# A change to a kernel

A Trainium2 kernel in raw Bass. Each change is traced through the code before it is run; then its result is given, and at the end why.

## The inputs

From the reference program:

~~~python
D_MODEL = 1024
BATCH = 1
SEQ = 512
DEPTH = 1
MIX_WIDTH = D_MODEL
MOBA_WIDTH = MIX_WIDTH // 2
MOBA_HEAD_DIM = 64
MOBA_HEADS = MOBA_WIDTH // MOBA_HEAD_DIM
MOBA_BLOCK = 256
MOBA_TOPK = 3
QUERY_CHUNK = 128
GDN_WIDTH = MIX_WIDTH - MOBA_WIDTH
GDN_HEAD_DIM = 128
GDN_HEADS = GDN_WIDTH // GDN_HEAD_DIM
GDN_CONV = 4
GDN_CHUNK = 64
IN_SPLITS = (MOBA_WIDTH,) * 4 + (GDN_WIDTH,) * 4 + (GDN_HEADS, GDN_HEADS)
IN_WIDTH = sum(IN_SPLITS)
RMS_EPS = 1e-6
NEG_INF = -1e30
CHUNK = 64
EPS = 1e-6
LRU_WIDTH = D_MODEL
LRU_HEADS = 8
LRU_HEAD_DIM = LRU_WIDTH // LRU_HEADS
LRU_CONV = 4
LRU_C = 8.0
CONV_WIDTH = D_MODEL
CONV_GROUPS = 8
CONV_K = 3
N_BRANCHES = 2
IN_COLS = 2 * LRU_WIDTH + 3 * CONV_WIDTH + N_BRANCHES * D_MODEL
PEER_HEADS = 8
PEER_NKEYS = 128
PEER_N = PEER_NKEYS * PEER_NKEYS
PEER_DKEY = 256
PEER_HALF = PEER_DKEY // 2
PEER_TOPK = 16
PEER_BLOCK = 128
_drawn_inputs = setup_inputs
def setup_inputs(seed=0):
    out = dict(first_inputs(seed))
    for name, value in second_inputs(seed + 1).items():
        if name != "x":
            out[name + "_2"] = value
    return out
def setup_inputs(seed=0):
    import zlib
    import numpy as np
    out = dict(_drawn_inputs(seed))
    spreads = {}
    factors = {'norm1_g_2': 2.831,
     'conv_a_b_2': 15.427,
     'b_a_2': 64.0,
     'b_x_2': 64.0,
     'norm2_g_2': 26.392,
     'final_g_2': 8.077}
    for name, (base, spread) in spreads.items():
        noise = np.random.default_rng([zlib.crc32(name.encode()), seed]).standard_normal(out[name].shape)
        drawn = base * np.exp(spread * noise) if base else spread * noise
        out[name] = __import__('jax').numpy.asarray(drawn.astype(out[name].dtype))
    for name, factor in factors.items():
        out[name] = (out[name] * factor).astype(out[name].dtype)
    return out
~~~

## The kernel

This version passes the check below. Parts that the changes do not touch are left out, as marked.

~~~python
from contextlib import ExitStack
from itertools import groupby
import concourse.bass as bass
from concourse import mybir
F32 = mybir.dt.float32
F32R = mybir.dt.float32r
BF16 = mybir.dt.bfloat16
U32 = mybir.dt.uint32
ALU = mybir.AluOpType
ACT = mybir.ActivationFunctionType
AX_X = mybir.AxisListType.X
P = 128
T = 512
TT = T // P
D = 1024
DC = D // P
# ... lines 17 to 22 left out
Z_FROM = 24
DP0 = 12
G_HEADS = 4
G_CONV = 4
BA = 2 * G_HEADS
LEVELS = 7
SEC = 256
L_HEADS = 8
PEER_HEADS, NKEYS, TOPK = 8, 128, 16
EXPERT_TILES = NKEYS
EARLY = 24
DENSE = T - P
LAST = TT - 1
SLOTS = 5
GROUPS = 2 * PEER_HEADS
COLS, _at = {}, 0
for _name, _n in (("norm_pre", 8), ("norm1", 8), ("norm2", 8), ("conv", 48), ("conv_a", 32),
                  ("conv_a_b", 8), ("b_a", 8), ("b_x", 8), ("conv_b", 24), ("lam", 8)):
    COLS[_name] = (_at, _n)
# ... lines 42 to 44 left out
class Chain:
    def __init__(self, eng, sem, i=None, per=0, done=0):
        self.eng, self.sem, self.i, self.per, self.n, self.done = eng, sem, i, per, 0, done
    def value(self):
        return self.done + self.n if self.i is None else self.i * self.per + (self.done + self.n)
    def add(self, ins):
        self.n += 1
        ins.then_inc(self.sem, 1)
    def wait(self):
        self.eng.wait_ge(self.sem, self.value())
    def __call__(self, ins):
        self.add(ins)
        self.wait()
    def end(self):
        assert self.i is None or self.n == self.per, (self.n, self.per)
def after(count):
    return count + 1
class Kit:
    def __init__(self, nc, ctx):
        self.nc, self.ctx, self.used, self.over = nc, ctx, [], []
    def sb(self, name, shape, dt=F32, ctx=None, side=None):
        return (ctx or self.ctx).enter_context(self.nc.sbuf_tensor(name, shape, dt, side=side))
    def sem(self, name):
        self.used.append(self.nc.alloc_semaphore(name=name))
        return self.used[-1]
    def credit(self):
        engines = (self.nc.sync, self.nc.scalar, self.nc.vector, self.nc.tensor)
        for n, sem in enumerate(self.used):
# ... lines 73 to 76 left out
        for _, group in groupby(enumerate(self.over), lambda at: at[1].num - at[0]):
            nums = [sem.num for _, sem in group]
            self.nc.gpsimd.sem_clear(range(nums[0], nums[-1] + 1))
        for sem in self.over:
# ... lines 81 to 83 left out
        self.over, self.used = self.over + self.used, []
    def sems(self, name, n):
        return [self.sem(f"{name}{i}") for i in range(n)]
def refined_rsqrt(chain, dve, out, root, square_sum, tmp, scale):
    chain(dve.tensor_scalar(square_sum, square_sum, scale, EPS, ALU.mult, ALU.add))
    chain(dve.reciprocal(out, root))
    chain(dve.tensor_tensor(tmp, out, out, ALU.mult))
    chain(dve.tensor_tensor(tmp, tmp, square_sum, ALU.mult))
# ... lines 92 to 99 stand in the diff
        k, stat = self.k, self.stat
        for t in range(TT):
            if x_in is not None:
                act.wait_ge(x_in[t], 16)
            act.activation(self.xs[t], k.xh[:, t, :], ACT.Square, accum_out=stat[:, t:t + 1]).then_inc(self.sq, 1)
        act.wait_ge(self.sq, TT)
        act.activation(stat[:, TT:2 * TT], stat[:, 0:TT], ACT.Sqrt, scale=1.0 / D, bias=k.eps[:, 0:1]).then_inc(self.root, 1)
# ... lines 107 to 119 stand in the diff
            dve.tensor_scalar(self.xs[t], k.xh[:, t, :], stat[:, 2 * TT + t:2 * TT + t + 1], None, ALU.mult
                              ).then_inc(self.scaled, 1)
    def lows(self, dve):
        k = self.k
        hi, lo = self.out
        for c in range(DC):
            dve.wait_ge(self.his, c + 1)
            dve.scalar_tensor_tensor(out=lo[:, c, :], in0=k.ps[c][:, :], scalar=k.cols[:, self.w0 + c:self.w0 + c + 1],
                                     in1=hi[:, c, :].bitcast(F32), op0=ALU.mult, op1=ALU.subtract).then_inc(self.los, 1)
    def tensor(self, pe):
        k = self.k
        for t in range(TT):
            pe.wait_ge(self.scaled, t + 1)
            for c in range(DC):
                mm = pe.transpose(k.ps[c][:, t * P:(t + 1) * P], self.xs[t][:, c * P:(c + 1) * P], k.ident[:, :])
                if t == TT - 1:
# ... lines 136 to 141 stand in the diff
    w_dram = io["w_in"][0].rearrange("(c p) n -> p c n", p=P)
    w0, n_ch = COLS["conv"][0], 3 * G_HEADS
    per, sections = SEC // P, 2
# ... lines 145 to 147 left out
    with ExitStack() as st:
        raw = [k.sb(f"p_raw{b}", [P, DC, SEC], ctx=st) for b in range(sections)]
        whi = [k.sb(f"p_whi{b}", [P, DC, SEC], F32R, ctx=st) for b in range(sections)]
        wlo = [k.sb(f"p_wlo{b}", [P, DC, SEC], F32R, ctx=st) for b in range(sections)]
# ... lines 152 to 154 left out
        bias = k.sb("p_bias", [P, 2, G_HEADS], ctx=st)
        z = k.sb("p_z", [P, 3, TT, G_HEADS], ctx=st)
        acc, sq, root = ([k.sb(f"p_{n}{b}", [P, T], ctx=st) for b in range(2)] for n in ("acc", "sq", "root"))
        raw_in, w_hi, w_lo = (k.sems(f"p_{n}", sections) for n in ("raw_in", "w_hi", "w_lo"))
        product, kept = k.sems("p_product", step), k.sems("p_kept", step)
        acc_done, silu_done, squared, summed, rooted, unit = (
            k.sems(f"p_{n}", 2) for n in ("acc_done", "silu_done", "squared", "summed", "rooted", "unit"))
        vec, w8_split, w8_product, ba_kept, bias_in, z_made, z_act, decay_rate, gates_done, masks = (
            k.sem(f"p_{n}") for n in ("vec", "w8_split", "w8_product", "ba_kept", "bias_in", "z_made", "z_act",
                                      "decay_rate", "gates_done", "masks"))
# ... lines 165 to 172 left out
        stat = k.sb("p_stat", [P, 4 * TT], ctx=st)
        rows = [k.sb(f"rows{n}", [P, P], ctx=st) for n in range(2)]
# ... lines 175 to 179 left out
        rows_in, other_rows_in, w8_in, ident_zero, ident_done, row_made, values_set, rows_turned, cols_done = (
            k.sem(n) for n in ("rows_in", "other_rows_in", "w8_in", "ident_zero", "ident_done", "row_made", "values_set", "rows_turned", "cols_done"))
# ... lines 182 to 192 left out
        norm = NormAndTurn(nc, k, "p_norm", src, "norm_pre", [late[:, t, :] for t in range(TT)], stat)
# ... lines 194 to 294 left out
                def high(i, b):
                    act.wait_ge(raw_in[b], after(i * 16 + 16))
                    act.activation(whi[b][:, :, :], raw[b][:, :, :], ACT.Copy).then_inc(w_hi[b], 1)
# ... lines 298 to 366 left out
                def low(i, b):
                    dve.wait_ge(w_hi[b], after(i + 1))
                    dve.tensor_tensor(wlo[b][:, :, :], raw[b][:, :, :], whi[b][:, :, :].bitcast(F32),
                                      ALU.subtract).then_inc(w_lo[b], 1)
# ... lines 371 to 437 left out
    hi, lo = xt
# ... lines 439 to 443 left out
        whi, wlo = ([k.sb(f"a_{n}{b}", [P, DC, P], F32R, ctx=st) for b in range(2)] for n in ("whi", "wlo"))
        raw_in, w_hi, w_lo = (k.sems(f"a_{n}", 2) for n in ("raw_in", "w_hi", "w_lo"))
# ... lines 446 to 454 left out
        stat = k.sb("a_stat", [P, 4, 4 * TT], ctx=st)
# ... lines 456 to 462 left out
        pair_ready, scored, logits_made, max_neg, exped, turned, kept_t, weighted, normed, vec = (
            k.sem(f"a_{n}") for n in ("pair_ready", "scored", "logits_made", "max_neg", "exped", "turned", "kept_t",
                                      "weighted", "normed", "vec"))
# ... lines 466 to 496 left out
                def turn(i, n):
                    p, b, qt = steps[n]
                    pe.wait_ge(exped, after(i * n_steps + n + 1))
                    pe.wait_ge(kept_t, before(i, n, 2))
                    for kt in range(qt + 1):
                        mm = pe.transpose(k.ps[2 + n % 2][:, kt * P:(kt + 1) * P], probs[:, n % 3, kt * P:(kt + 1) * P], k.ident[:, :])
                    mm.then_inc(turned, 1)
# ... lines 504 to 554 left out
                def low(j):
                    dve.wait_ge(w_hi[j % 2], after(j // 2 + 1))
                    dve.tensor_tensor(wlo[j % 2][:, :, :], raw[j % 2][:, :, :], whi[j % 2][:, :, :].bitcast(F32), ALU.subtract
                                      ).then_inc(w_lo[j % 2], 1)
# ... lines 559 to 590 left out
                def high(j):
                    if j >= 2:
                        act.wait_ge(raw_in[j % 2], after(j // 2 * 16))
                        act.wait_ge(z_product, after(j - 1))
                    act.activation(whi[j % 2][:, :, :], raw[j % 2][:, :, :], ACT.Copy).then_inc(w_hi[j % 2], 1)
# ... lines 596 to 615 left out
def delta_prepare(nc, k, qkv, gates, kept):
    beta, g = gates
    H = G_HEADS
    heads = lambda ap: ap.rearrange("p (h n) -> p h n", h=H)
    with ExitStack() as st:
        two = lambda name: [k.sb(f"d_{name}{a}", [P, H, P], ctx=st) for a in range(2)]
        qst, kst, vst, dec, at, m, mt, x, tmp = (two(n) for n in ("q", "k", "v", "dec", "at", "m", "mt", "x", "tmp"))
# ... lines 623 to 631 left out
        with nc.Block() as block:
# ... lines 633 to 730 left out
            def _(pe):
                with pe.Fori(0, TT // 2) as i:
# ... lines 733 to 769 left out
                    for lv in range(1, LEVELS):
# ... lines 771 to 777 left out
                        for a in range(2):
# ... lines 779 to 784 left out
                            for h in range(H):
                                if lv < last:
# ... lines 787 to 793 stand in the diff
    o = mixed[:, :, half:D]
    heads = lambda ap: ap.rearrange("p (h n) -> p h n", h=H)
    order = (4, 5, 0, 1, 2, 3)
    with ExitStack() as st:
        late_w = [[k.sb(f"o1_{n}{c}", [P, D], F32R, ctx=st) for n in ("whi", "wlo")] for c in range(2, DC)]
        S = k.sb("s_S", [P, H, P], ctx=st)
# ... lines 800 to 802 left out
        stat = k.sb("m_stat", [P, 4, TT * H], ctx=st)
        norm_w = k.sb("m_norm_w", [P, 1], ctx=st)
        m32 = k.sb("m_m32", [P, 4, T], ctx=st)
# ... lines 806 to 809 left out
        raw = [*(flat(x_raw[:, n, :, :]) for n in range(5)), last_raw[:, :], *(flat(x_raw[:, n, :, :]) for n in range(5, 7))]
        first_w = [[k.sb(f"o1_{n}{c}", [P, D], F32R, ctx=st) for n in ("whi", "wlo")] for c in range(2)]
# ... lines 812 to 828 stand in the diff
        k.begin()
        with nc.Block() as block:
            @block.sync
            def _(sp):
                for c in range(6):
                    sp.dma_start(raw[c], io["w_out"][0, c * P:(c + 1) * P, :]).then_inc(raw_in[c], 16)
# ... lines 835 to 846 left out
            def _(pe):
# ... lines 848 to 906 left out
                def part(c, n):
                    t, f = n // 2, slice(n % 2 * T, n % 2 * T + T)
                    for x, w in ((hi, whi), (hi, wlo), (lo, whi)):
                        mm = pe.matmul(k.ps[n][:, :], x[:, c, t * P:(t + 1) * P], w[c][:, f],
                                       start=(c == 0 and x is hi and w is whi), stop=(c == DC - 1 and x is lo))
                    if c == DC - 1:
                        mm.then_inc(closed, 1)
# ... lines 914 to 927 left out
                pe.wait_ge(s["w_lo"], DC)
                for n in range(2 * LAST):
                    for c in (6, 7):
                        part(c, n)
                pe.wait_ge(s["m32_d"], 4)
# ... lines 933 to 938 stand in the diff
                    dve.wait_ge(s["sq_done"], t + 1)
                    dve.tensor_reduce(stat[:, 0, t * H:(t + 1) * H], sq[:, t, :, :], AX_X, ALU.add).then_inc(s["summed"], 1)
                dve.memset(S[:, :, :], 0.0).then_inc(s_done, 1)
                dve.tensor_scalar(neg[:, :, :], kept["rates"][:, :, 0, :], -1.0, None, ALU.mult).then_inc(neg_done, 1)
# ... lines 943 to 979 left out
                        dve.tensor_scalar(v, v, stat[:, 2, t * H + h:t * H + h + 1], None, ALU.mult).then_inc(s["scaled"], 1)
                dve.wait_ge(s["w_in"], 16)
                dve.wait_ge(s["lo_done"], 4)
                def gate(c):
                    dve.wait_ge(s["turned_d"], c - 3)
                    dve.wait_ge(s["silu_d"], c - 3)
                    dve.scalar_tensor_tensor(out=m32[:, c % 4, :], in0=k.ps[6 + c % 2][:, :], scalar=norm_w[:, 0:1],
                                             in1=z_proj[:, c, :], op0=ALU.mult, op1=ALU.mult).then_inc(s["m32_d"], 1)
                def low(c):
                    dve.wait_ge(s["hi_d"], c - 3)
                    dve.tensor_tensor(lo[:, c, :], m32[:, c % 4, :], hi[:, c, :].bitcast(F32), ALU.subtract).then_inc(s["lo_d"], 1)
                for c in (4, 6):
                    gate(c)
                    gate(c + 1)
                    low(c)
# ... lines 995 to 1001 stand in the diff
                    dve.wait_ge(post_rooted, t + 1)
                    refined_rsqrt(chain, dve, inverse, root, square_sum, tmp, 1.0 / D)
                    for n in range(2 * t, 2 * t + 2):
                        f = slice(n % 2 * T, n % 2 * T + T)
                        if n >= 2:
                            dve.wait_ge(total, n - 1)
                        dve.scalar_tensor_tensor(out=normed[n % 2], in0=k.ps[n][:, :], scalar=inverse,
# ... lines 1009 to 1014 stand in the diff
                    pool.wait_ge(s["copied"], c + 1)
                    pool.wait_ge(s["silu_a"], c + 1)
                    pool.tensor_tensor(m32[:, c % 4, :], m32[:, c % 4, :], z_proj[:, c, :], ALU.mult).then_inc(s["m32_done"], 1)
                def low(c):
                    pool.wait_ge(s["hi_done"], c + 1)
                    pool.tensor_tensor(lo[:, c, :], m32[:, c % 4, :], hi[:, c, :].bitcast(F32), ALU.subtract).then_inc(s["lo_done"], 1)
# ... lines 1021 to 1024 left out
                    pool.tensor_tensor(wlo[c], raw[c], whi[c].bitcast(F32), ALU.subtract).then_inc(s["w_lo"], 1)
# ... lines 1026 to 1036 left out
            def _(act):
# ... lines 1038 to 1045 left out
                def high(c):
                    act.wait_ge(s["m32_done"], c + 1)
                    act.activation(hi[:, c, :], m32[:, c % 4, :], ACT.Copy).then_inc(s["hi_done"], 1)
# ... lines 1049 to 1089 left out
                act.wait_ge(s["summed"], TT)
                act.activation(stat[:, 1, :], stat[:, 0, :], ACT.Sqrt, scale=1.0 / P, bias=k.eps[:, 0:1]).then_inc(s["rooted"], 1)
                for c in range(4, DC):
# ... lines 1093 to 1103 stand in the diff
                        if n >= 2:
                            act.wait_ge(half_squared, n - 1)
                        act.activation(junk[n % 2], k.ps[n][:, :], ACT.Square,
                                       accum_out=halves[:, t, n % 2:n % 2 + 1]).then_inc(half_squared, 1)
# ... lines 1108 to 1127 stand in the diff
            def _(sp):
                for c in range(2, DC):
# ... lines 1130 to 1176 stand in the diff
def mixers(nc, k, io, src, out, raw, split_to, out_raw):
    hi, lo = src
# ... lines 1179 to 1181 left out
    with ExitStack() as st:
        whi, wlo = split_to
        w_gate = k.sb("x_w_gate", [P, 2, P], ctx=st)
        work = k.sb("x_work", [P, 15, T], ctx=st)
        xc, r, ig, tau, den, e, a, mult, h, ge, vb, cv, yb, sa, sb_ = (work[:, n, :] for n in range(15))
        rate = k.sb("x_rate", [P, 4, L_HEADS], ctx=st)
        raw_in, w_hi, w_lo, product = (k.sems(f"x_{n}", 7) for n in ("raw_in", "w_hi", "w_lo", "product"))
        names = ("gate_in", "rate_act", "rate_done", "xc_done", "r_ready", "i_ready", "r_done", "i_done", "tau_done",
                 "sqrt_in", "mult_done", "vb_kept", "ge_done", "sa_done", "sb_done", "m_done", "hi_done", "lo_done", "vec", "cv_done", "bb_done", "out_hi")
        s = {n: k.sem(f"x_{n}") for n in names}
        lam0, nl = COLS["lam"]
        col = lambda name, i, j=0, per=L_HEADS: k.cols[:, bass.ds(i + (COLS[name][0] + j * per), 1)]
# ... lines 1194 to 1201 stand in the diff
                def load(i, first):
                    for n in range(7):
                        if not first:
                            sp.wait_ge(w_lo[n], after(i))
                            sp.dma_start(raw[n][:, :, :], w_dram[:, :, bass.ds(i * P + W_COLUMNS[n] * D, P)]).then_inc(raw_in[n], 16)
# ... lines 1207 to 1219 left out
            def _(dve):
                def split(i, n, first=False):
                    if not first:
                        dve.wait_ge(raw_in[n], after(i * 16))
                        dve.wait_ge(product[n], after(i))
# ... lines 1225 to 1231 stand in the diff
                    split(0, n, True)
                order = Chain(dve, s["rate_done"], done=1)
# ... lines 1234 to 1319 left out
            def _(pe):
# ... lines 1321 to 1329 left out
                def sections(i, first=False):
# ... lines 1331 to 1344 left out
                    section(i, GA)
                    pe.wait_ge(s["sa_done"], after(i))
# ... lines 1347 to 1353 stand in the diff
            @block.scalar
            def _(act):
                act.activation(rate[:, 3, :], k.cols[:, lam0:lam0 + nl], ACT.Abs).then_inc(s["rate_act"], 1)
                act.wait_ge(s["rate_act"], after(1))
                act.activation(rate[:, 0, :], rate[:, 3, :], ACT.Exp, scale=-1.0).then_inc(s["rate_act"], 1)
                norm.highs(act)
                act.wait_ge(s["rate_done"], after(4 + 1 + 2 * (ATANH_TERMS - 2) + 5))
                with act.Fori(0, L_HEADS) as i:
# ... lines 1362 to 1371 left out
                    act.activation(mult[:, :], den[:, :], ACT.Sqrt, scale=-1.0).then_inc(s["mult_done"], 1)
# ... lines 1373 to 1375 left out
                    act.activation(sa[:, :], k.ps[5][:, :], ACT.Sigmoid).then_inc(s["sa_done"], 1)
                    act.wait_ge(product[MB], after(i + 1))
# ... lines 1378 to 1384 stand in the diff
    w_dram = io["peer_wq_2"][0].rearrange("(c p) n -> p c n", p=P)
    steps = 4
    per = GROUPS // steps
    heads = H // steps
    sections = 2 * steps
# ... lines 1390 to 1397 stand in the diff
        rest = k.sb("k_rest", [P, TT * per, NKEYS], ctx=st)
        top = k.sb("k_top", [P, TT * per, K], ctx=st)
# ... lines 1400 to 1405 left out
        total = k.sb("k_total", [P, 2, steps, pairs], ctx=st)
        pos = k.sb("k_pos", [P, pairs, K], U32, ctx=st)
        part = k.sb("k_part", [P, 2, pairs, K], U32, ctx=st)
# ... lines 1409 to 1424 left out
        raw_in, w_hi, w_lo = k.sems("k_raw_in", 2), k.sems("k_w_hi", 4), k.sems("k_w_lo", 4)
# ... lines 1426 to 1431 left out
        def low(eng, sec):
            b = sec % 4
            eng.wait_ge(w_hi[b], after(sec // 4 + 1))
            eng.tensor_tensor(wlo[b][:, :, :], raw[sec % 2][:, :, :], whi[b][:, :, :].bitcast(F32), ALU.subtract
                              ).then_inc(w_lo[b], 1)
# ... lines 1437 to 1444 stand in the diff
                for sec in range(sections):
                    if sec >= 2:
                        sp.wait_ge(w_lo[(sec - 2) % 4], after((sec - 2) // 4 + 1))
                        sp.dma_start(raw[sec % 2][:, :, :], w_dram[:, :, sec * SEC:(sec + 1) * SEC]).then_inc(raw_in[sec % 2], 16)
                    if sec == 1:
                        sp.dma_start(sc[1][:, :, :], keys).then_inc(s["keys_in"], 16)
                        sp.dma_start(residual, k.xh[:, :, :]).then_inc(s["residual_out"], 16)
# ... lines 1452 to 1474 left out
            def _(pe):
# ... lines 1476 to 1486 left out
                def scores(i, n):
                    pe.wait_ge(q_kept[n], after(i + 1))
                    for t in range(TT):
# ... lines 1490 to 1496 stand in the diff
                for g in range(GROUPS):
                    mm = pe.transpose(k.ps[4 + g // 4][:, g % 4 * P:(g % 4 + 1) * P], sc[1][:, g, :], k.ident[:, :])
                    if g % 4 == 3:
                        mm.then_inc(s["keys_turned"], 1)
                def turn(e):
                    if e >= EARLY:
                        return
                    pe.wait_ge(u_in[e % 2], after(16 * (e // 2 + 1)))
                    if e:
                        pe.wait_ge(u_copied, after(4 * e))
                    for c in range(DC):
                        mm = pe.transpose(k.ps[c // 4][:, c % 4 * P:(c % 4 + 1) * P], u_raw[e % 2][:, c * P:(c + 1) * P],
                                          k.ident[:, :])
                    mm.then_inc(u_turned, 1)
# ... lines 1511 to 1544 left out
            def _(act):
                def high(sec):
                    b = sec % 4
                    if sec >= 2:
                        act.wait_ge(raw_in[sec % 2], after(16 * (sec // 2)))
                    if sec >= 4:
                        act.wait_ge(product[2 * (sec % 2) + 1], after(sec // 2 - 1))
                    act.activation(whi[b][:, :, :], raw[sec % 2][:, :, :], ACT.Copy).then_inc(w_hi[b], 1)
                def copy(e):
# ... lines 1554 to 1558 left out
                    else:
                        act.wait_ge(w_lo[3], after(2))
                    if e >= 4:
                        act.wait_ge(u_product, after(e - 3))
                    for f in range(2):
# ... lines 1564 to 1570 stand in the diff
                    act.wait_ge(s["keys_turned"], after(n + 1))
                    act.activation(kt[:, 4 * n:4 * n + 4, :].rearrange("p g n -> p (g n)"), k.ps[4 + n][:, :], ACT.Copy
# ... lines 1573 to 1608 left out
            def _(pool):
                for sec in range(4, sections):
                    low(pool, sec)
                for e in range(EARLY):
                    pool.wait_ge(u_copied, after(4 * (e + 1)))
                    pool.tensor_tensor(u_lo[e % 4], u_turn[e % 2], u_hi[e % 4].bitcast(F32), ALU.subtract).then_inc(u_low, 1)
# ... lines 1615 to 1627 stand in the diff
                for i in range(steps):
# ... lines 1629 to 1704 left out
                dve.tensor_copy(by_step(rows["weight"][:, :]), of_last(2)).then_inc(rows_done, 1)
# ... lines 1706 to 1714 left out
PER = 4
TOK_TILE = 4
# ... lines 1717 to 1725 left out
    hi, lo = src
# ... lines 1727 to 1736 left out
        raw = [k.xh[:, 2 + b, :] for b in range(2)]
# ... lines 1738 to 1762 left out
        def ahead(n, u, by=1):
# ... lines 1764 to 1778 left out
        rest, gain = k.sb("v_residual", [P, TT, D], ctx=st), rows["slots"][PER]
# ... lines 1780 to 1783 left out
        acted, weighed, summed = (k.sem(f"v_{n}") for n in ("acted", "weighed", "summed"))
        v_rounds = EXPERT_TILES // PER
        tiles_at = lambda at, n: spread[:, at:at + DC * n, :].rearrange("p (t a) n -> p t (a n)", t=n)
        y, junk = tiles_at(0, TT), tiles_at(DC * TT, 2)
        stat = k.sb("v_stat", [P, 4, TT], ctx=st)
# ... lines 1789 to 1791 left out
        gain_in, res_in, closed, added, squared, rooted, vec, done, stored = (
            k.sem(f"v_{n}") for n in ("gain_in", "res_in", "closed", "added", "squared", "rooted", "vec", "done", "stored"))
# ... lines 1794 to 1911 left out
                def turn(n, u):
                    b, before = place(n, u)
                    pe.wait_ge(s["raw_in"][b], after(before * 16))
                    pe.wait_ge(s["lo_done"][b], after(before * 2))
                    for f in range(2):
                        for c in range(4 * f, 4 * f + 4):
                            mm = pe.transpose(k.ps[2 * b + f][:, c % 4 * P:(c % 4 + 1) * P], raw[b][:, c * P:(c + 1) * P], k.ident[:, :])
                        mm.then_inc(s["turned"][b], 1)
# ... lines 1920 to 1978 left out
                def low(n, u):
                    b, before = place(n, u)
                    for f in range(2):
                        dve.wait_ge(s["hi_done"][b], after(before * 2 + (f + 1)))
                        dve.tensor_tensor(ulo[b][:, 4 * f:4 * f + 4, :], k.ps[2 * b + f][:, :].rearrange("p (c n) -> p c n", c=4),
                                          uhi[b][:, 4 * f:4 * f + 4, :].bitcast(F32), ALU.subtract).then_inc(s["lo_done"][b], 1)
# ... lines 1985 to 2097 left out
                def high(n, u):
                    b, before = place(n, u)
                    act.wait_ge(s["product"][b], after(before))
                    for f in range(2):
                        act.wait_ge(s["turned"][b], after(before * 2 + (f + 1)))
                        act.activation(uhi[b][:, 4 * f:4 * f + 4, :], k.ps[2 * b + f][:, :].rearrange("p (c n) -> p c n", c=4),
                                       ACT.Copy).then_inc(s["hi_done"][b], 1)
# ... lines 2105 to 2170 left out
def build(nc, io, out):
    with ExitStack() as ctx:
        k = Kit(nc, ctx)
        k.ps = [ctx.enter_context(nc.psum_tensor(f"bank{b}", [P, T], F32)) for b in range(8)]
        k.ident = k.sb("ident", [P, P])
        k.cols = k.sb("cols", [P, NCOLS])
        k.eps = k.sb("eps", [P, 1])
        k.row = k.sb("row", [P, NKEYS])
        k.xh = k.sb("xh", [P, TT, D])
        k.norm_stat = k.sb("norm_stat", [P, 4 * TT])
        w_in_2 = io["w_in_2"][0].rearrange("(c p) n -> p c n", p=P)
        x_right, o_right = ctx.enter_context(ExitStack()), ctx.enter_context(ExitStack())
        with ExitStack() as st:
# ... lines 2184 to 2188 left out
            mixed = k.sb("mixed", [P, TT, D], ctx=st)
            z_proj = k.sb("z_proj", [P, DC, T], ctx=st)
            gates = (k.sb("beta", [P, TT, G_HEADS], ctx=st), k.sb("g", [P, TT, G_HEADS], ctx=st))
            rates = k.sb("kept_rates", [P, TT, 2, G_HEADS], ctx=st)
            with ExitStack() as st2:
                proj = k.sb("proj", [P, Z_FROM, T], ctx=st2)
                with ExitStack() as st3:
                    xt = (k.sb("xt_hi", [P, DC, T], F32R, ctx=st3), k.sb("xt_lo", [P, DC, T], F32R, ctx=st3))
# ... lines 2197 to 2201 left out
                x_raw = k.sb("x_raw", [P, 7, DC, P], ctx=x_right, side="right")
                qkv = proj[:, DP0:Z_FROM, :]
                kept = {n: proj[:, at:at + TT, :].rearrange("p c (h n) -> p c h n", h=G_HEADS)
                        for n, at in (("intra", Q0), ("inv", K0), ("kdec", V0))}
                kept["v"] = x_raw[:, 5:7, :, :].rearrange("p a (t h) n -> p (a t) h n", h=G_HEADS)
                kept["rates"] = rates
                delta_prepare(nc, k, qkv, gates, kept)
# ... lines 2209 to 2215 stand in the diff
        w_query = io["peer_wq_2"][0].rearrange("(c p) n -> p c n", p=P)
        q_right = ctx.enter_context(ExitStack())
        with ExitStack() as st:
            mt = (k.sb("g_hi", [P, DC, T], F32R, ctx=st), k.sb("g_lo", [P, DC, T], F32R, ctx=st))
            o_raw = [k.sb(f"o2_raw{b}", [P, D], ctx=st) for b in range(2)]
            split_to = tuple([k.sb(f"x_{n}{s}", [P, DC, P], F32R, ctx=st) for s in range(7)] for n in ("whi", "wlo"))
            with ExitStack() as st2:
                xt = (k.sb("xt2_hi", [P, DC, T], F32R, ctx=st2), k.sb("xt2_lo", [P, DC, T], F32R, ctx=st2))
                mixers(nc, k, io, xt, mt, [x_raw[:, n, :, :] for n in range(7)], split_to, o_raw)
# ... lines 2225 to 2233 stand in the diff
        weights = nc.dram_tensor("weights", (EXPERT_TILES, P, DENSE - P), F32, kind="Internal").ap()
        with ExitStack() as st:
            chosen = k.sb("chosen", [P, 3, DENSE + TOK_TILE], ctx=st)
            rows = {"x": k.sb("row_x", [P, D], ctx=st), "index": k.sb("row_index", [P, P], U32, ctx=st),
# ... lines 2238 to 2244 stand in the diff
            rows["dot"] = k.sb("row_dot", [P, P], ctx=st)
            rows["slots"] = [k.sb(f"row_slot{n}", [P, D], ctx=st) for n in range(SLOTS)]
            expert_products(nc, k, io, xt, chosen, rows, acts, early_out, weights, spread, residual, out)
# ... lines 2248 to 2252 left out
def kernel(**inputs):
# ... lines 2254 to 2257 left out
    arrays, io = {}, {}
    for name in _INS:
        a = _np.ascontiguousarray(inputs[name])
        arrays[f"in_{name}_dram"] = a
        io[name] = nc.dram_tensor(f"in_{name}_dram", a.shape, mybir.dt.from_np(a.dtype), kind="ExternalInput").ap()
# ... lines 2263 to 2266 left out
~~~

## The check

Each version is built for the chip and then run in the instruction-level simulator with its race detector on. The run must end, and the outputs must be finite and agree with the reference within bounds. A version can fail by a data race, a semaphore race, a deadlock, NaN or inf, wrong values, a read of memory that it has not written, or a refusal by the build. The simulator fills memory that was never written with NaN and refuses most reads of bytes that still belong to an earlier tile.

## Change 1, to the kernel above

~~~diff
--- before.py
+++ after.py
@@ -92,8 +92,8 @@
     chain(dve.tensor_scalar(tmp, tmp, -0.5, 1.5, ALU.mult, ALU.add))
     chain(dve.tensor_tensor(out, out, tmp, ALU.mult))
 class NormAndTurn:
-    def __init__(self, nc, k, tag, out, weight, xs, stat, rooted=False):
-        self.k, self.out, self.w0, self.xs, self.stat, self.rooted = k, out, COLS[weight][0], xs, stat, rooted
+    def __init__(self, nc, k, tag, out, weight, xs, stat, in_banks=False):
+        self.k, self.out, self.w0, self.xs, self.stat, self.in_banks = k, out, COLS[weight][0], xs, stat, in_banks
         self.vec, self.sq, self.root, self.scaled, self.turned, self.his, self.los = (
             k.sem(f"{tag}_{n}") for n in ("vec", "sq", "root", "scaled", "turned", "hi", "lo"))
     def squares(self, act, x_in=None):
@@ -107,13 +107,13 @@
     def highs(self, act):
         k = self.k
         for c in range(DC):
-            act.wait_ge(self.turned, c + 1)
+            if not self.in_banks:
+                act.wait_ge(self.turned, c + 1)
             act.activation(self.out[0][:, c, :], k.ps[c][:, :], ACT.Copy, scale=k.cols[:, self.w0 + c:self.w0 + c + 1]
                            ).then_inc(self.his, 1)
     def scale(self, dve):
         k, stat = self.k, self.stat
-        if not self.rooted:
-            dve.wait_ge(self.root, 1)
+        dve.wait_ge(self.root, 1)
         refined_rsqrt(Chain(dve, self.vec), dve, stat[:, 2 * TT:3 * TT], stat[:, TT:2 * TT], stat[:, 0:TT],
                       stat[:, 3 * TT:4 * TT], 1.0 / D)
         for t in range(TT):
@@ -136,6 +136,33 @@
                     mm.then_inc(self.turned, 1)
     def low_ready(self, pe, c):
         pe.wait_ge(self.los, c + 1)
+class NextNorm:
+    def __init__(self, k, tag, xs, total):
+        self.k, self.xs, self.total, self.stat = k, xs, total, k.norm_stat
+        self.squared, self.rooted, self.vec, self.scaled = (k.sem(f"{tag}_next_{n}") for n in ("squared", "rooted", "vec", "scaled"))
+    def square(self, act, t):
+        k, stat = self.k, self.stat
+        act.wait_ge(self.total, 2 * t + 2)
+        act.activation(self.xs[t], k.xh[:, t, :], ACT.Square, accum_out=stat[:, t:t + 1]).then_inc(self.squared, 1)
+        act.wait_ge(self.squared, t + 1)
+        act.activation(stat[:, TT + t:TT + t + 1], stat[:, t:t + 1], ACT.Sqrt, scale=1.0 / D, bias=k.eps[:, 0:1]).then_inc(self.rooted, 1)
+    def scale(self, dve, chain, t):
+        k, stat = self.k, self.stat
+        square_sum, root, inverse, tmp = (stat[:, n * TT + t:n * TT + t + 1] for n in range(4))
+        dve.wait_ge(self.rooted, t + 1)
+        refined_rsqrt(chain, dve, inverse, root, square_sum, tmp, 1.0 / D)
+        dve.tensor_scalar(self.xs[t], k.xh[:, t, :], inverse, None, ALU.mult).then_inc(self.scaled, 1)
+    def turn(self, pe):
+        k = self.k
+        pe.wait_ge(self.scaled, LAST)
+        for c in range(DC):
+            if c == 2 * LAST:
+                pe.wait_ge(self.total, 2 * TT)
+            for t in range(LAST):
+                pe.transpose(k.ps[c][:, t * P:(t + 1) * P], self.xs[t][:, c * P:(c + 1) * P], k.ident[:, :])
+        pe.wait_ge(self.scaled, TT)
+        for c in range(DC):
+            pe.transpose(k.ps[c][:, LAST * P:T], self.xs[LAST][:, c * P:(c + 1) * P], k.ident[:, :])
 def project_first(nc, k, io, src, w8, proj, gates, z_raw):
     hi, lo = src
     beta, g = gates
@@ -787,7 +814,7 @@
                                     pe.matmul(b1[:, h, :], mt[a][:, h, :], x[a][:, h, :], start=True, stop=True)
                                 mm = pe.matmul(b2[:, h, :], x[a][:, h, :], mt[a][:, h, :], start=True, stop=True)
                             mm.then_inc(s["dm_ready"][a], 1)
-def scan_gate_project(nc, k, io, gates, kept, qkv, mixed, z_proj, xt, x_raw, last_raw, stat_next, next_loads):
+def scan_gate_project(nc, k, io, gates, kept, qkv, mixed, z_proj, xt, x_raw, last_raw, next_loads):
     hi, lo = xt
     beta, _ = gates
     H, half = G_HEADS, A_HEADS * A_DH
@@ -812,17 +839,17 @@
         whi, wlo = ([pair[n][:, :] for pair in first_w + late_w] for n in range(2))
         sq = kept["v"]
         post_w = zv[:, :, :, :].rearrange("p a h n -> p (a h n)")
-        squares = [mixed[:, n, :] for n in range(2)]
-        junk, normed = ([mixed[:, n, f * T:(f + 1) * T] for f in range(2)] for n in (2, 3))
+        junk, normed = ([m32[:, n + f, :] for f in range(2)] for n in (0, 2))
         ks, qs, tz, intra, upd, z_done, vn_done, o_kept, o_done, s_done, neg_done = (
             k.sem(f"s_{n}") for n in ("ks", "qs", "tz", "intra", "upd", "z_done", "vn_done", "o_kept", "o_done", "s_done", "neg_done"))
         names = ("w_in", "sq_done", "summed", "rooted", "vec", "scaled", "silu_a", "silu_d", "turned", "turned_d", "copied", "m32_done", "hi_done",
                  "lo_done", "m32_d", "hi_d", "lo_d", "w_hi", "w_lo")
         s = {n: k.sem(f"m_{n}") for n in names}
         raw_in = k.sems("o1_raw_in", DC)
-        closed, next_in, total_squared, total, post_in, half_squared, sums_done, post_rooted, post_vec, normed_done = (
-            k.sem(f"o1_{n}") for n in ("closed", "next_in", "total_squared", "total", "post_in", "half_squared", "sums_done", "rooted",
+        closed, next_in, total, post_in, half_squared, sums_done, post_rooted, post_vec, normed_done = (
+            k.sem(f"o1_{n}") for n in ("closed", "next_in", "total", "post_in", "half_squared", "sums_done", "rooted",
                                        "vec", "normed_done"))
+        following = NextNorm(k, "o1", [mixed[:, t, :] for t in range(TT)], total)
         KS, TZ, UPD, QS, INTRA = 0, 2, 4, 6, 7
         pairs = [(h, h // 2, slice(h % 2 * P, (h % 2 + 1) * P)) for h in range(H)]
         a_bank = (KS, KS + 1, QS, KS)
@@ -933,6 +960,7 @@
                 for n in range(2 * LAST, 2 * TT):
                     for c in range(DC):
                         part(c, n)
+                following.turn(pe)
             @block.vector
             def _(dve):
                 def sum_squares(t):
@@ -995,7 +1023,7 @@
                     low(c + 1)
                 chain = Chain(dve, post_vec)
                 dve.wait_ge(post_in, 16)
-                for t in range(TT):
+                def post(t):
                     square_sum, root, inverse, tmp = (post_stat[:, n, t:t + 1] for n in range(4))
                     dve.wait_ge(half_squared, 2 * t + 2)
                     dve.tensor_tensor(square_sum, halves[:, t, 0:1], halves[:, t, 1:2], ALU.add).then_inc(sums_done, 1)
@@ -1009,6 +1037,14 @@
                                                  in1=post_w[:, f], op0=ALU.mult, op1=ALU.mult).then_inc(normed_done, 1)
                         dve.wait_ge(normed_done, n + 1)
                         dve.tensor_tensor(k.xh[:, t, f], k.xh[:, t, f], normed[n % 2], ALU.add).then_inc(total, 1)
+                post(0)
+                post(1)
+                following.scale(dve, chain, 0)
+                post(2)
+                following.scale(dve, chain, 1)
+                following.scale(dve, chain, 2)
+                post(3)
+                following.scale(dve, chain, 3)
             @block.gpsimd
             def _(pool):
                 def gate(c):
@@ -1093,11 +1129,6 @@
                     weight_high(c)
                 for c in range(4, DC):
                     high_delta(c)
-                def square(t):
-                    act.wait_ge(total, 2 * t + 2)
-                    if t >= 2:
-                        act.wait_ge(total_squared, t - 1)
-                    act.activation(squares[t % 2], k.xh[:, t, :], ACT.Square, accum_out=stat_next[:, t:t + 1]).then_inc(total_squared, 1)
                 for t in range(TT):
                     for n in range(2 * t, 2 * t + 2):
                         act.wait_ge(closed, n + 1)
@@ -1108,20 +1139,23 @@
                     act.wait_ge(sums_done, t + 1)
                     act.activation(post_stat[:, 1, t:t + 1], post_stat[:, 0, t:t + 1], ACT.Sqrt, scale=1.0 / D, bias=k.eps[:, 0:1]
                                    ).then_inc(post_rooted, 1)
+                    if t == 1:
+                        act.wait_ge(s["turned"], 4)
+                        act.wait_ge(s["turned_d"], 4)
                     if t:
-                        square(t - 1)
-                square(TT - 1)
-                act.wait_ge(total_squared, TT)
-                act.activation(stat_next[:, TT:2 * TT], stat_next[:, 0:TT], ACT.Sqrt, scale=1.0 / D, bias=k.eps[:, 0:1])
-def project_out(nc, k, tag, weight, src, raw, stat_next, next_loads, ahead):
+                        following.square(act, t - 1)
+                    if t == 2:
+                        following.square(act, t)
+                following.square(act, LAST)
+def project_out(nc, k, tag, weight, src, raw, ahead, query_raw, query, query_hi, query_lo):
     hi, lo = src
     with ExitStack() as st:
-        whi, wlo = ahead
+        whi, wlo = ([*part, *part, *(k.sb(f"{tag}_{n}{c}", [P, D], F32R, ctx=st) for c in range(4, DC))] for part, n in zip(ahead, ("whi", "wlo")))
         warm = k.sb(f"{tag}_warm", [P, 1], ctx=st)
-        raw_in, w_hi, w_lo = k.sems(f"{tag}_raw_in", 2), k.sems(f"{tag}_w_hi", 2), k.sems(f"{tag}_w_lo", 2)
-        used, summed, next_in, total_squared, total = (
-            k.sem(f"{tag}_{n}") for n in ("used", "summed", "next_in", "total_squared", "total"))
-        squares = k.sb(f"{tag}_squares", [P, 2, D], ctx=st)
+        xs = k.sb(f"{tag}_xs", [P, TT, D], ctx=st)
+        raw_in, w_hi, w_lo, query_in = (k.sems(f"{tag}_{n}", 2) for n in ("raw_in", "w_hi", "w_lo", "query_in"))
+        used, summed, total, query_split, vec = (k.sem(f"{tag}_{n}") for n in ("used", "summed", "total", "query_split", "vec"))
+        following = NextNorm(k, tag, [xs[:, t, :] for t in range(TT)], total)
         k.begin()
         with nc.Block() as block:
             @block.sync
@@ -1130,47 +1164,58 @@
                     if c >= 4:
                         sp.wait_ge(w_lo[c % 2], c // 2 - 1)
                     sp.dma_start(raw[c % 2][:, :], weight[c * P:(c + 1) * P, :]).then_inc(raw_in[c % 2], 16)
-                for to, part in next_loads:
-                    sp.dma_start(to, part).then_inc(next_in, 16)
-                sp.wait_ge(next_in, 16 * len(next_loads))
+                    if c == 4:
+                        for n in range(2):
+                            sp.dma_start(query_raw[n][:, :, :], query[n]).then_inc(query_in[n], 16)
+                for n in range(2):
+                    sp.wait_ge(query_in[n], 16)
             @block.vector
             def _(dve):
                 for c in range(2, DC):
                     b = c % 2
                     dve.wait_ge(raw_in[b], 16 * (c // 2))
-                    dve.wait_ge(used, c - 1)
-                    dve.tensor_copy(whi[b][:, :], raw[b][:, :]).then_inc(w_hi[b], 1)
+                    if c < 4:
+                        dve.wait_ge(used, c - 1)
+                    dve.tensor_copy(whi[c][:, :], raw[b][:, :]).then_inc(w_hi[b], 1)
                     dve.wait_ge(w_hi[b], c // 2)
-                    dve.tensor_tensor(wlo[b][:, :], raw[b][:, :], whi[b][:, :].bitcast(F32), ALU.subtract).then_inc(w_lo[b], 1)
-                for n in range(2 * TT):
-                    t, f = n // 2, slice(n % 2 * T, n % 2 * T + T)
-                    dve.wait_ge(summed, n + 1)
-                    dve.tensor_tensor(k.xh[:, t, f], k.xh[:, t, f], k.ps[n][:, :], ALU.add).then_inc(total, 1)
+                    dve.tensor_tensor(wlo[c][:, :], raw[b][:, :], whi[c][:, :].bitcast(F32), ALU.subtract).then_inc(w_lo[b], 1)
+                dve.wait_ge(query_split, 1)
+                dve.tensor_tensor(query_lo[:, :, :], query_raw[0][:, :, :], query_hi[:, :, :].bitcast(F32), ALU.subtract)
+                chain = Chain(dve, vec)
+                for t in range(TT):
+                    for n in range(2 * t, 2 * t + 2):
+                        f = slice(n % 2 * T, n % 2 * T + T)
+                        dve.wait_ge(summed, n + 1)
+                        dve.tensor_tensor(k.xh[:, t, f], k.xh[:, t, f], k.ps[n][:, :], ALU.add).then_inc(total, 1)
+                    following.scale(dve, chain, t)
             @block.tensor
             def _(pe):
-                for c in range(DC):
+                def part(c, n):
+                    t, f = n // 2, slice(n % 2 * T, n % 2 * T + T)
+                    for x, w in ((hi, whi), (hi, wlo), (lo, whi)):
+                        mm = pe.matmul(k.ps[n][:, :], x[:, c, t * P:(t + 1) * P], w[c][:, f],
+                                       start=(c == 0 and x is hi and w is whi), stop=(c == DC - 1 and x is lo))
+                    return mm
+                for c in range(4):
                     if c >= 2:
-                        pe.wait_ge(w_lo[c % 2], c // 2)
+                        pe.wait_ge(w_lo[c % 2], 1)
                     for n in range(2 * TT):
-                        t, f = n // 2, slice(n % 2 * T, n % 2 * T + T)
-                        for x, w in ((hi, whi), (hi, wlo), (lo, whi)):
-                            mm = pe.matmul(k.ps[n][:, :], x[:, c, t * P:(t + 1) * P], w[c % 2][:, f],
-                                           start=(c == 0 and x is hi and w is whi), stop=(c == DC - 1 and x is lo))
-                        if c == DC - 1:
-                            mm.then_inc(summed, 1)
-                    if c < DC - 1:
-                        mm.then_inc(used, 1)
+                        mm = part(c, n)
+                    mm.then_inc(used, 1)
+                for n in range(2 * TT):
+                    for c in range(4, DC):
+                        if n == 0:
+                            pe.wait_ge(w_lo[c % 2], c // 2)
+                        mm = part(c, n)
+                    mm.then_inc(summed, 1)
+                following.turn(pe)
             @block.scalar
             def _(act):
                 act.activation(warm[:, :], k.eps[:, :], ACT.Sqrt)
+                act.wait_ge(query_in[0], 16)
+                act.activation(query_hi[:, :, :], query_raw[0][:, :, :], ACT.Copy).then_inc(query_split, 1)
                 for t in range(TT):
-                    act.wait_ge(total, 2 * t + 2)
-                    if t >= 2:
-                        act.wait_ge(total_squared, t - 1)
-                    act.activation(squares[:, t % 2, :], k.xh[:, t, :], ACT.Square, accum_out=stat_next[:, t:t + 1]
-                                   ).then_inc(total_squared, 1)
-                act.wait_ge(total_squared, TT)
-                act.activation(stat_next[:, TT:2 * TT], stat_next[:, 0:TT], ACT.Sqrt, scale=1.0 / D, bias=k.eps[:, 0:1])
+                    following.square(act, t)
 XA, VB, CB, BB, GA, MA, MB = range(7)
 W_COLUMNS = {XA: 0, GA: 1, VB: 2, BB: 3, CB: 4, MA: 5, MB: 6}
 ATANH_TERMS = 9
@@ -1194,8 +1239,7 @@
         VEC = 17
         w_out_in = k.sem("x_w_out_in")
         k.credit()
-        norm = NormAndTurn(nc, k, "x_norm", src, "norm1",
-                           [work[:, 2 * t:2 * t + 2, :].rearrange("p a n -> p (a n)") for t in range(TT)], k.norm_stat, rooted=True)
+        norm = NormAndTurn(nc, k, "x_norm", src, "norm1", None, k.norm_stat, in_banks=True)
         with nc.Block() as block:
             @block.sync
             def _(sp):
@@ -1225,7 +1269,6 @@
                     dve.tensor_copy(whi[n][:, :, :], raw[n][:, :, :]).then_inc(w_hi[n], 1)
                     dve.wait_ge(w_hi[n], after(i + 1))
                     dve.tensor_tensor(wlo[n][:, :, :], raw[n][:, :, :], whi[n][:, :, :].bitcast(F32), ALU.subtract).then_inc(w_lo[n], 1)
-                norm.scale(dve)
                 split(0, XA, True)
                 norm.lows(dve)
                 for n in range(1, 7):
@@ -1347,7 +1390,6 @@
                     section(i, MA)
                     pe.wait_ge(s["sb_done"], after(i))
                     section(i, MB)
-                norm.tensor(pe)
                 sections(0, True)
                 with pe.Fori(1, L_HEADS) as i:
                     sections(i)
@@ -1378,7 +1420,7 @@
                     act.activation(sb_[:, :], k.ps[6][:, :], ACT.Sigmoid).then_inc(s["sb_done"], 1)
                     act.wait_ge(s["m_done"], after(i + 1))
                     act.activation(mhi[:, i, :], h[:, :], ACT.Copy).then_inc(s["hi_done"], 1)
-def choose_experts(nc, k, io, src, raw, chosen, rows, residual, acts, early_out):
+def choose_experts(nc, k, io, src, raw, query_hi, query_lo, chosen, rows, residual, acts, early_out):
     H, K, LOW = PEER_HEADS, TOPK, -3.0e38
     hi, lo = src
     keys = io["peer_subkeys_2"][0].rearrange("h s n c -> n (h s) c")
@@ -1390,8 +1432,8 @@
     pairs = TT * heads
     ROW0, MID, CAND = K, K + 7 * 8, K + 7 * 8 + 8
     with ExitStack() as st:
-        whi = [k.sb(f"k_whi{b}", [P, DC, SEC], F32R, ctx=st) for b in range(4)]
-        wlo = [k.sb(f"k_wlo{b}", [P, DC, SEC], F32R, ctx=st) for b in range(4)]
+        whi = [query_hi, *(k.sb(f"k_whi{b}", [P, DC, SEC], F32R, ctx=st) for b in range(1, 4))]
+        wlo = [query_lo, *(k.sb(f"k_wlo{b}", [P, DC, SEC], F32R, ctx=st) for b in range(1, 4))]
         qt = k.sb("k_qt", [P, per, T], ctx=st)
         sc = [k.sb(f"k_sc{b}", [P, TT * per, NKEYS], ctx=st) for b in range(2)]
         kt = k.sb("k_t", [P, GROUPS, P], ctx=st)
@@ -1437,8 +1479,7 @@
         gain = k.sb("k_gain", [P, D], ctx=st)
         gain_in, row_made, rows_done = k.sem("k_gain_in"), k.sem("k_row_made"), k.sem("k_rows_done")
         k.credit()
-        xs = [a[:, 8 * n:8 * n + 8, :].rearrange("p g n -> p (g n)") for a in (sc[0], rest) for n in range(2)]
-        norm = NormAndTurn(nc, k, "k_norm", src, "norm2", xs, k.norm_stat, rooted=True)
+        norm = NormAndTurn(nc, k, "k_norm", src, "norm2", None, k.norm_stat, in_banks=True)
         with nc.Block() as block:
             @block.sync
             def _(sp):
@@ -1490,7 +1531,6 @@
                         mm = pe.matmul(k.ps[4 + t][:, n * P:(n + 1) * P], qt[:, n, t * P:(t + 1) * P],
                                        kt[:, i * per + n, :], start=True, stop=True)
                     mm.then_inc(scored[n], 1)
-                norm.tensor(pe)
                 pe.wait_ge(q_kept[0], after(0))
                 queries(0, 0, 0, True).then_inc(product[0], 1)
                 pe.wait_ge(s["keys_in"], after(16))
@@ -1564,7 +1604,6 @@
                         half = slice(f * T, (f + 1) * T)
                         act.activation(u_turn[e % 2][:, half], k.ps[f][:, :], ACT.Copy).then_inc(u_copied, 1)
                         act.activation(u_hi[e % 4][:, half], k.ps[f][:, :], ACT.Copy).then_inc(u_copied, 1)
-                high(0)
                 norm.highs(act)
                 high(1)
                 for n in range(4):
@@ -1615,13 +1654,14 @@
             @block.vector
             def _(dve):
                 order = Chain(dve, s["vec"], done=1)
-                norm.scale(dve)
-                low(dve, 0)
+                dve.sem_inc(w_hi[0], 1)
+                dve.sem_inc(w_lo[0], 1)
                 norm.lows(dve)
                 low(dve, 1)
                 dve.wait_ge(gain_in, after(16))
-                dve.wait_ge(norm.scaled, TT)
-                dve.tensor_tensor(rows["x"][:, :], xs[LAST], gain[:, :], ALU.mult).then_inc(row_made, 1)
+                inverse_of_last = k.norm_stat[:, 2 * TT + LAST:2 * TT + TT]
+                dve.scalar_tensor_tensor(out=rows["x"][:, :], in0=k.xh[:, LAST, :], scalar=inverse_of_last, in1=gain[:, :],
+                                         op0=ALU.mult, op1=ALU.mult).then_inc(row_made, 1)
                 dve.wait_ge(row_made, after(1))
                 for sec in range(2, 4):
                     low(dve, sec)
@@ -2209,7 +2249,7 @@
                 k.end_stage()
             last_raw = k.sb("o1_raw", [P, D], ctx=o_right, side="right")
             xt = tuple(k.sb(f"mt_{n}", [P, DC, T], F32R, ctx=o_right, side="right") for n in ("hi", "lo"))
-            scan_gate_project(nc, k, io, gates, kept, qkv, mixed, z_proj, xt, x_raw, last_raw, k.norm_stat,
+            scan_gate_project(nc, k, io, gates, kept, qkv, mixed, z_proj, xt, x_raw, last_raw,
                               [(x_raw[:, n, :, :], w_in_2[:, :, W_COLUMNS[n] * D:W_COLUMNS[n] * D + P]) for n in range(7)])
             k.end_stage()
         o_right.close()
@@ -2225,9 +2265,10 @@
                 k.end_stage()
             x_right.close()
             q_raw = [k.sb(f"q_raw{b}", [P, DC, SEC], ctx=q_right, side="right") for b in range(2)]
-            project_out(nc, k, "o2", io["w_out_2"][0], mt, o_raw, k.norm_stat,
-                        next_loads=[(q_raw[n][:, :, :], w_query[:, :, n * SEC:(n + 1) * SEC]) for n in range(2)],
-                        ahead=tuple([part[n][:, :, :].rearrange("p c n -> p (c n)") for n in (XA, VB)] for part in split_to))
+            query_hi, query_lo = (k.sb(f"q_{n}", [P, DC, SEC], F32R, ctx=q_right, side="right") for n in ("hi", "lo"))
+            project_out(nc, k, "o2", io["w_out_2"][0], mt, o_raw,
+                        tuple([part[n][:, :, :].rearrange("p c n -> p (c n)") for n in (XA, VB)] for part in split_to),
+                        q_raw, [w_query[:, :, n * SEC:(n + 1) * SEC] for n in range(2)], query_hi, query_lo)
             k.end_stage()
         residual = nc.dram_tensor("residual", (P, TT, D), F32, kind="Internal").ap()
         acts = nc.dram_tensor("acts", (EXPERT_TILES, P, DENSE), F32, kind="Internal").ap()
@@ -2238,7 +2279,7 @@
                     "weight": k.sb("row_weight", [P, P], ctx=st)}
             xt = (k.sb("xt3_hi", [P, DC, T], F32R, ctx=st), k.sb("xt3_lo", [P, DC, T], F32R, ctx=st))
             early_out = [nc.alloc_semaphore(name=f"early_out{n}") for n in range(4)]
-            choose_experts(nc, k, io, xt, q_raw, chosen, rows, residual, acts, early_out)
+            choose_experts(nc, k, io, xt, q_raw, query_hi, query_lo, chosen, rows, residual, acts, early_out)
             k.end_stage()
             q_right.close()
             spread = k.sb("u_spread", [P, NKEYS, P], ctx=st)
~~~

### Trace

**Step 1. Hunks in order.**
- `NormAndTurn`: `rooted` becomes `in_banks`; `highs` drops its wait on `turned` when it is set.
- New `NextNorm`: semaphores `squared`, `rooted`, `vec`, `scaled`; uses `k.norm_stat`, `xs[t]`, and banks 0..7 in `turn`.
- `scan_gate_project`: `junk` = `m32[:, 0..1, :]`, `normed` = `m32[:, 2..3, :]`; `following` takes `mixed[:, t, :]` as `xs`.
- Its tensor block ends with `following.turn(pe)`.
- Its vector block: `post(t)` with `following.scale` interleaved.
- Its scalar block: `following.square` calls and waits on `turned`, `turned_d`.
- `project_out`: four more weight pairs, `xs`, the query split, a `part` loop.
- `mixers`: `norm.scale` and `norm.tensor` removed.
- `choose_experts`: slot 0 of `whi`/`wlo` is `query_hi`/`query_lo`; `sem_inc` stands in for the first split; `rows["x"]` comes from `k.xh`.
- `build`: allocates `q_hi`, `q_lo` and passes the new arguments.

**Step 2. `junk` and `normed` in `m32`.** Each slice is [P, 512] F32, the same size as before. ACT writes `junk[0]` = `m32[:, 0]` only after `closed >= 1`, which comes from `part(7, 0)` on `lo[:, 7]`. DVE's `low(7)` produces that operand, and `low` waits on `hi_d`. The PE wait on `lo_d` is in left-out lines. DVE writes `normed` after its own `low` calls, each of which waited for ACT's read through `hi_d`. Pool's reads of `m32` precede `dve.wait_ge(s["lo_done"], 4)`. Nothing wrong appears in the printed lines.

**Step 3. Banks in `turn`.** Could PE overwrite a bank that is still being read? `scaled >= 3` follows `post(2)`, so `total` = 6 and banks 0..5 have been read. ACT's Square reads are ordered through `half_squared`, which DVE waited for. For c = 6, `pe.wait_ge(self.total, 2 * TT)` requires 8. The banks are closed by those two waits.

**Step 4. ACT loop by hand, `scan_gate_project`.** TT = 4. The calls are `if t: following.square(act, t - 1)`, `if t == 2: following.square(act, t)`, and after the loop `following.square(act, LAST)`.
- t = 0: no square.
- t = 1: `square(0)`, waits `total >= 2`; `squared` = 1, `rooted` = 1.
- t = 2: `square(1)`, then `square(2)` with `total >= 6`; `squared` = 3, `rooted` = 3.
- t = 3: `if t` is true, so `square(2)` runs again; `squared` = 4, `rooted` = 4.
- After the loop: `square(3)`, `squared` = 5, `rooted` = 5.

So there are five squares for four tiles. Does any guard skip the repeat? `if t:` has no upper bound, so none does.

**Step 5. Does anything deadlock first?** DVE runs post(0), post(1), scale(0), post(2), scale(1), scale(2), post(3), scale(3). ACT at t = 2 needs `sums_done >= 3`, which DVE gives after scale(0), fed by `square(0)`. `square(2)` needs `total` = 6 from post(2), whose `post_rooted` = 3 has been issued already. At t = 3 ACT needs `sums_done >= 4`, which DVE gives after scale(1) and scale(2), both fed at t = 2. No cycle exists.

**Step 6. What the second `square(2)` touches.** It writes `self.xs[2]` = `mixed[:, 2, :]` and `stat[:, 2:3]`, guarded by `total >= 6`, already met. ACT reaches it after `sums_done >= 4`, so DVE's `scale(2)`, which wrote the normalized row there, lies before it. PE reads the same bytes: `pe.wait_ge(self.scaled, LAST)` passes at 3, and then `pe.transpose(..., self.xs[t][:, c * P:(c + 1) * P], ...)` runs with t = 2 for c = 0..7. No semaphore that PE raises after those transposes is awaited by ACT: the transposes in `turn` increment nothing. PE does not wait for `squared` either. For c = 0..5 the reads and ACT's write are wholly unordered. For c = 6 and 7 PE waits for `total` = 8, which depends on `post_rooted` = 4; ACT issues that before the second square, so this does not order them either. The Trainium skill's overview calls unsynchronised concurrent access by independent engines a real hazard. This is a data race on SBUF, present on every schedule.

**Step 7. Further effects of the extra trip.** In the repeat, `act.wait_ge(self.squared, t + 1)` asks for 3, already met, so the Sqrt reads `stat[:, 2:3]` with no wait on the Square that accumulates it. In `square(3)` the wait asks for 4, which the repeat met, so that Sqrt too can read `stat[:, 3:4]` before it is complete. The Trainium skill's VectorE page reports a ScalarE accumulator output read stale as the next operation's `scale` operand when no semaphore stands between. The pair here is of the same sort. DVE's `scale(3)` waits for `rooted >= 4`, which the repeated `square(2)` satisfies, so it may read `stat[:, 7:8]` before `square(3)` writes it. It may also write `xs[3]` while ACT's Square writes it. Wherever the order permits, squares of row 2 replace its normalized values.

**Step 8. `project_out`.** Here ACT calls `following.square(act, t)` once per t, so counts and waits agree. `sp` at c = 6 waits for `w_lo[0] >= 2`, met by c = 2 and 4. PE at n = 0 waits for `c // 2`, reaching 3 on both. Slots 0..1 are rewritten only for c = 2, 3, after `used >= 1` and `used >= 2`. Printed tiles come to about 32 + 8 + 56 + 32 + 16 + 16 + 16 KiB plus 16 KiB for `xh` and small ones, near 194 KiB, under about 208.

**Step 9. `mixers` and `choose_experts`.** `highs` reads banks filled in the preceding block. Slot 0 of the query split is complete in `project_out`. The `sem_inc` calls give `w_hi[0]` and `w_lo[0]` the one count that each replaced instruction gave. `inverse_of_last` is column 11 of `norm_stat`, written by `scale(3)`. `scalar_tensor_tensor` with SBUF operands is legal on DVE. No fault shows in these printed lines.

**Step 10. Weighing.** The certain fault is the repeated `square(2)` at t = 3, whose write of `mixed[:, 2, :]` is unordered with PE's transposes of it. The shared statistics and `xs[3]` add further races in the same block. Wrong values would follow, but the race detector should meet the unordered accesses first. The forecast is a data race.

Verdict before the run: it fails with a data race (chance of passing: 4 in 100).

### Result

The version failed with a data race.

~~~text
RaceCondition: Single-core race (core 0)
WRITE(mixed) without proper synchronization with prior op READ(mixed) which is PE instruction #1713, but this WRITE is only synchronized with PE instructions through #1710.
Prior Instruction I-3878 :  PE Matmult out=[dt.float32@bank0_set+256:[[512, 128], [1, 128]]] in=[dt.float32@ident_set:[[128, 128], [1, 128]], dt.float32@mixed_set+2048:[[4096, 128], [1, 128]]] start_tensor_calc=True stop_tensor_calc=True is_transpose=True tile_size=(128, 128) tile_position=(0, 0) 
Current Instruction I-4370 : ACT Activation wait:S[o1_total]>=6 out=[dt.float32@mixed_set+2048:[[4096, 128], [1, 1024]], dt.float32@norm_stat_set+2:[[16, 128], [1, 1]]] in=[dt.float32@xh_set+2048:[[4096, 128], [1, 1024]], 0, 1, 0] func=ActivationFunctionType.Square  update:S[o1_next_squared]++1
~~~

## Trying a fix

Steps 4 and 6 found this. The ACT write of `mixed` at offset 2048, waiting for `o1_total` >= 6, is the repeated `square(2)` at t = 3. The PE transpose of those bytes is its unordered reader. Each row must be squared once, so the repeat has to go.

~~~diff
--- before.py
+++ after.py
@@ -1143,5 +1143,5 @@
                         act.wait_ge(s["turned"], 4)
                         act.wait_ge(s["turned_d"], 4)
-                    if t:
+                    if 0 < t < LAST:
                         following.square(act, t - 1)
                     if t == 2:
~~~

The calls become `square(0)` at t = 1, `square(1)` and `square(2)` at t = 2, and `square(3)` after the loop, so `squared` and `rooted` end at 4 and every wait counts its own row. DVE's scale(1) and scale(2) are still fed before post(3), so no cycle arises. What remains is a fault hidden behind the first: left-out readers of `mixed` or `m32`, or the tight space and new semaphores of `project_out`. The printed lines show none. Chance of passing: 88 in 100.

The patched version passed the check.

The pass confirms that one square per row removes the reported race and leaves none that the simulator finds in `mixed`, `m32` or `project_out`; the patched version was not run on a chip. It cures the fault: the extra call is gone and no wait was added. It gives up nothing the change set out to do. `project_out` already squares each row once and needs no mending.

## Why change 1 failed

The deciding rule is that engines are ordered only by semaphores; the Trainium skill's overview calls unsynchronised access to the same memory a real hazard. Before the change, the block squared each row once into scratch, `squares[t % 2]`, in which no normalized row was kept, and the next block scaled and turned the rows after the boundary. A chip running the failing version could transpose squares in place of normalized values (not run).

The trace in hindsight. The forecast of a data race was right. Step 4 decided it by running the ACT loop by hand: five squares for four tiles. Step 6 found the pair that the detector reported. Step 7's further faults, the `squared` waits met one call early and `scale(3)` released by `rooted` = 4 from the repeat, follow from the same extra call. No run shows them, and the patched version, with four calls, does not have them. Step 2 left the PE wait on `lo_d` to unprinted lines, and step 9 rested on printed lines only; the patched version's pass supports both in the simulator.

To carry over. When a per-tile call is moved between trips of a loop, list the calls for every trip including the last. A repeated call can write its buffer again after the consumer has been released, and it can advance counting semaphores that later waits rely on.
